# A change to a kernel

A Trainium2 kernel in Tile for eight cores. Each change is traced through the code before it is run; then its result is given, and at the end why.

## The inputs

From the reference program:

~~~python
D_MODEL = 1024
BATCH = 1
SEQ = 256
DEPTH = 2
D_RNN = 1408
RNN_BLOCKS = 16
RNN_BW = D_RNN // RNN_BLOCKS
CONV_WIDTH = 4
LRU_C = 8.0
N_HEADS = 16
HEAD_DIM = 64
N_KV_GROUPS = 4
HEADS_PER_GROUP = N_HEADS // N_KV_GROUPS
CMP_BLOCK = 32
CMP_STRIDE = 16
CMP_HIDDEN = 256
SEL_BLOCK = 64
N_SEL = 16
WINDOW = 512
Q_BLOCK = 128
SEL_Q_BLOCK = 32
FORCE_SCORE = 1.0e4
ROPE_THETA = 10000.0
NSA_IN = N_HEADS * HEAD_DIM + 6 * N_KV_GROUPS * HEAD_DIM + 3 * N_HEADS
D_FF = 3584
N_EXPERTS = 8
TOP_K = 2
RMS_EPS = 1e-6
kernel_name = "hybrid_rglru_nsa_moe_trunk"
_drawn_inputs = setup_float32
def setup_float32(seed: int = 0) -> dict:
    key = jax.random.key(0)
    ks = iter(jax.random.split(key, 40))
    n_a = (DEPTH + 1) // 2
    n_b = DEPTH // 2
    f32 = jnp.float32
    def nrm(shape, fan_in):
        return jax.random.normal(next(ks), shape, f32) * (fan_in ** -0.5)
    def small(shape, s=0.02):
        return jax.random.normal(next(ks), shape, f32) * s
    u = jax.random.uniform(next(ks), (n_a, D_RNN), f32, minval=0.9, maxval=0.999)
    s = u ** (1.0 / LRU_C)
    lam = jnp.log(s) - jnp.log1p(-s)
    return {
        "x": jax.random.normal(next(ks), (BATCH, SEQ, D_MODEL), f32),
        "norm_mix": 1.0 + small((DEPTH, D_MODEL), 0.05),
        "norm_ffn": 1.0 + small((DEPTH, D_MODEL), 0.05),
        "norm_final": 1.0 + small((D_MODEL,), 0.05),
        "lru_w_in": nrm((n_a, D_MODEL, 2 * D_RNN), D_MODEL),
        "lru_b_in": small((n_a, 2 * D_RNN)),
        "lru_conv_w": nrm((n_a, CONV_WIDTH, D_RNN), CONV_WIDTH),
        "lru_conv_b": small((n_a, D_RNN)),
        "lru_w_a": nrm((n_a, RNN_BLOCKS, RNN_BW, RNN_BW), RNN_BW),
        "lru_b_a": small((n_a, D_RNN), 0.1),
        "lru_w_i": nrm((n_a, RNN_BLOCKS, RNN_BW, RNN_BW), RNN_BW),
        "lru_b_i": small((n_a, D_RNN), 0.1),
        "lru_lambda": lam,
        "lru_w_out": nrm((n_a, D_RNN, D_MODEL), D_RNN),
        "lru_b_out": small((n_a, D_MODEL)),
        "nsa_w_in": nrm((n_b, D_MODEL, NSA_IN), D_MODEL),
        "nsa_cmp_pe": small((n_b, 2, CMP_BLOCK, HEAD_DIM), 0.1),
        "nsa_cmp_w1": nrm((n_b, 2, CMP_BLOCK * HEAD_DIM, CMP_HIDDEN), CMP_BLOCK * HEAD_DIM),
        "nsa_cmp_w2": nrm((n_b, 2, CMP_HIDDEN, HEAD_DIM), CMP_HIDDEN),
        "nsa_w_out": nrm((n_b, N_HEADS * HEAD_DIM, D_MODEL), N_HEADS * HEAD_DIM),
        "ffn_w_gate": nrm((n_a, D_MODEL, D_FF), D_MODEL),
        "ffn_w_up": nrm((n_a, D_MODEL, D_FF), D_MODEL),
        "ffn_w_down": nrm((n_a, D_FF, D_MODEL), D_FF),
        "moe_w_router": nrm((n_b, D_MODEL, N_EXPERTS), D_MODEL),
        "moe_w_gate": nrm((n_b, N_EXPERTS, D_MODEL, D_FF), D_MODEL),
        "moe_w_up": nrm((n_b, N_EXPERTS, D_MODEL, D_FF), D_MODEL),
        "moe_w_down": nrm((n_b, N_EXPERTS, D_FF, D_MODEL), D_FF),
    }
def setup_float32(seed=0):
    import zlib
    import numpy as np
    out = dict(_drawn_inputs(seed))
    spreads = {}
    factors = {}
    for name, (base, spread) in spreads.items():
        noise = np.random.default_rng([zlib.crc32(name.encode()), seed]).standard_normal(out[name].shape)
        drawn = base * np.exp(spread * noise) if base else spread * noise
        out[name] = __import__('jax').numpy.asarray(drawn.astype(out[name].dtype))
    for name, factor in factors.items():
        out[name] = (out[name] * factor).astype(out[name].dtype)
    return out
def setup_inputs():
    return {k: jnp.asarray(v).astype(jnp.bfloat16) for k, v in setup_float32(0).items()}
~~~

## The kernel

This version passes the check below. Parts that the changes do not touch are left out, as marked.

~~~python
import numpy as np
import ml_dtypes
from concourse import bass, mybir
BF = mybir.dt.bfloat16
F32 = mybir.dt.float32
AF = mybir.ActivationFunctionType
OP = mybir.AluOpType
AX = mybir.AxisListType
GROUPS = [list(range(8))]
CORES = ("core_a", "core_b", "hbm")
EPS = 1e-6
NEG = -1.0e30
CAP = 256
# ... lines 14 to 32 left out
C_ID, C_PERM, C_TRI, C_ONE, C_MASK, C_SEL, C_IOTA, C_CM, C_END = (
# ... lines 34 to 53 left out
    fr = 10000.0 ** (-np.arange(half, dtype=np.float32) / half)
# ... lines 55 to 60 left out
def kernel(tc, ins, outs):
    nc = tc.nc
    out = outs[0]
    V, S, T, G, D = nc.vector, nc.scalar, nc.tensor, nc.gpsimd, nc.sync
    pid = nc.partition_id()
    grp = nc.s_assert_within(pid >> 1, 0, 3, skip_runtime_bounds_check_because="partition_id is below 8")
    cb_np, tr_np = _consts()
    cbd = nc.inline_tensor(cb_np, name="cst_bf")
# ... lines 69 to 152 stand in the diff
        V.tensor_tensor(out=sp[:, 1], in0=lam, in1=sp[:, 0], op=OP.min)
        V.tensor_scalar(out=sp[:, 0], in0=sp[:, 0], scalar1=0.0, scalar2=None, op0=OP.max)
        S.activation(out=sp[:, 1], in_=sp[:, 1], func=AF.Exp)
        S.activation(out=sp[:, 1], in_=sp[:, 1], func=AF.Ln, bias=1.0)
        V.tensor_tensor(out=sp[:, 0], in0=sp[:, 0], in1=sp[:, 1], op=OP.add)
        V.tensor_scalar(out=sp[:, 2], in0=sp[:, 0], scalar1=4.0, scalar2=None, op0=OP.mult)
        V.tensor_scalar(out=sp[:, 3], in0=sp[:, 0], scalar1=-4.0, scalar2=None, op0=OP.mult)
        hb = fr.tile([88, 4], F32, name="hb")
        V.tensor_scalar(out=hb[:], in0=vec[:, 14:18], scalar1=0.5, scalar2=None, op0=OP.mult)
        diag = fr.tile([88, 2, 4, 88], BF, name="diag")
        for b in range(2):
            for k in range(4):
# ... lines 165 to 171 stand in the diff
                for k in range(4):
                    for j in range(2):
                        T.transpose(ptv[:, k, j, :], h[:, j, (4 * q + k) * 128:(4 * q + k + 1) * 128], ident)
                for k in range(4):
                    dk = 4 * q + k
                    src = pt[:, k * 256:(k + 1) * 256]
                    sc = gcol[:, gbase + dk:gbase + dk + 1]
                    if k % 2 == 0:
                        V.tensor_scalar(out=hT[:, dk, :], in0=src, scalar1=sc, scalar2=None, op0=OP.mult)
                    else:
                        S.activation(out=hT[:, dk, :], in_=src, func=AF.Copy, scale=sc)
            return hT
        def evac(dst, src, i):
            if i % 2 == 0:
                V.tensor_copy(out=dst, in_=src)
# ... lines 187 to 193 stand in the diff
                                                     rearrange="R (S p) f -> S (R p) f")
                cc.wait_inc(cc.sems[0], inc, acquire=[lf])
            for h in range(2):
                for j in range(2):
                    T.matmul(accs[h][0:64, :], cb[:, C_SEL + 64 * j:C_SEL + 64 * j + 64],
                             land[:, j, 512 * h:512 * h + 512], start=False, stop=(j == 1))
        def gather_rows(hown, name, dt=BF, width=1024):
# ... lines 201 to 209 left out
        def acc_init(hi, lo, bias):
            accs = [bank("acc%d" % h) for h in range(2)]
            for h in range(2):
                cs = slice(512 * h, 512 * h + 512)
                T.matmul(accs[h][0:64, :], ident[0:64, 0:64], hi[:, cs], start=True, stop=False)
                if lo is not None:
                    T.matmul(accs[h][0:64, :], ident[0:64, 0:64], lo[:, cs], start=False, stop=False)
                if bias is not None:
                    T.matmul(accs[h][0:64, :], cb[0:1, C_ONE:C_ONE + 64], bias[:, cs], start=False, stop=False)
            return accs
# ... lines 220 to 230 stand in the diff
            S.activation(out=dst[:, 512:1024], in_=accs[1][0:64, :], func=AF.Copy, scale=r)
        def split_hi_lo(accs):
            hi = wk.tile([64, 1024], BF, name="xhi")
            lo = wk.tile([64, 1024], BF, name="xlo")
            for h in range(2):
                cs = slice(512 * h, 512 * h + 512)
                V.tensor_copy(out=hi[:, cs], in_=accs[h][0:64, :])
                V.tensor_tensor(out=lo[:, cs], in0=accs[h][0:64, :], in1=hi[:, cs], op=OP.subtract)
            return hi, lo
        def boundary(part, accs, name):
            exchange_sum(part, accs)
            r = rstd_own(accs)
            hown = wk.tile([64, 1024], BF, name="hown")
            scale_rows(accs, r, hown)
# ... lines 245 to 316 stand in the diff
                    po = bank("po")
                    for k in range(kt):
                        T.matmul(po[:, :], lhs(k, j), rhs(k, h), start=(k == 0), stop=(k == kt - 1))
# ... lines 320 to 353 stand in the diff
        gt = fr.tile([128, 2, 2, 3], F32, name="gt")
        kT = fr.tile([64, 5, 256], BF, name="kT")
        cT = fr.tile([128, 2, 128], BF, name="cT")
# ... lines 357 to 370 stand in the diff
            V.tensor_tensor(out=t2[:, :, 0, :], in0=pav[:, :, 1, :], in1=sinb, op=OP.mult)
            V.tensor_tensor(out=t2[:, :, 1, :], in0=pav[:, :, 0, :], in1=sinb, op=OP.mult)
            qv = qk[:, j].rearrange("p (n s c) -> p n s c", n=5, s=2)
            V.tensor_tensor(out=qv[:, :, 0, :], in0=t1[:, :, 0, :], in1=t2[:, :, 0, :], op=OP.subtract)
            V.tensor_tensor(out=qv[:, :, 1, :], in0=t1[:, :, 1, :], in1=t2[:, :, 1, :], op=OP.add)
            pt = bankh("pt")
# ... lines 377 to 382 left out
            S.copy(out=kT[:, 3:5, 128 * j:128 * j + 128], in_=ptv[:, 3:5, :])
            for kv, o in ((0, 256), (1, 640)):
                V.tensor_copy(out=cT[0:64, kv, 64 * j:64 * j + 64], in_=pt[0:64, o:o + 64])
                S.copy(out=cT[64:128, kv, 64 * j:64 * j + 64], in_=pt[0:64, o + 64:o + 128])
        ph = bank("ph")
        phv = ph[:, 0:60].rearrange("p (c n) -> p c n", c=4)
# ... lines 389 to 395 stand in the diff
        hg = fr.tile([128, 4, 15], BF, name="hg")
        V.tensor_tensor(out=hx[:], in0=phv, in1=peb[:].unsqueeze(2).to_broadcast([128, 4, 15]), op=OP.add)
        V.tensor_tensor(out=ht[:], in0=hx[:], in1=hx[:], op=OP.mult)
        V.tensor_scalar(out=ht[:], in0=ht[:], scalar1=0.044715, scalar2=1.0, op0=OP.mult, op1=OP.add)
        V.tensor_tensor(out=ht[:], in0=ht[:], in1=hx[:], op=OP.mult)
        S.activation(out=ht[:], in_=ht[:], func=AF.Tanh, scale=0.7978845608028654)
        V.scalar_tensor_tensor(out=hg[:], in0=ht[:], scalar=1.0, in1=hx[:], op0=OP.add, op1=OP.mult)
# ... lines 403 to 406 left out
        for a in range(2):
            T.matmul(pvv[0:15, 0:64], hg[:, 2 + a, :], w2[:, 1, a, :], start=(a == 0), stop=(a == 1))
        kcT = fr.tile([64, 15], BF, name="kcT")
        vcc = fr.tile([15, 64], BF, name="vcc")
        S.activation(out=kcT[:], in_=pk[0:64, 0:15], func=AF.Copy, scale=0.5)
        S.activation(out=vcc[:], in_=pvv[0:15, 0:64], func=AF.Copy, scale=0.5)
# ... lines 413 to 424 stand in the diff
                pvw = pscore[:, 0:2 * K].rearrange("p (h k) -> p h k", h=2)
                msk = cb[:, C_MASK + 256 - K:C_MASK + 256].unsqueeze(1).to_broadcast([128, 2, K])
                T.matmul(pvw, ident, msk, start=True, stop=False)
                for h in range(2):
                    T.matmul(pvw[:, h, :], kT[:, h, q0], kT[:, 3 + br, 0:K], start=False, stop=(h == 1))
                V.tensor_reduce(out=mx[:, br, :], in_=pvw, axis=AX.X, op=OP.max)
                V.tensor_scalar(out=mx[:, br, :], in0=mx[:, br, :], scalar1=-0.125, scalar2=None, op0=OP.mult)
                for h in range(2):
                    S.activation(out=P[:, br, h, 0:K], in_=pvw[:, h, :], func=AF.Exp, scale=0.125,
                                 bias=mx[:, br, h:h + 1], accum_out=sm[:, br, h:h + 1])
            pc = bank("pc")
            pcv = pc[:, 0:30].rearrange("p (h k) -> p h k", h=2)
# ... lines 437 to 443 stand in the diff
            V.tensor_tensor(out=ec[:], in0=ec[:], in1=mx[:, 2, :].unsqueeze(2).to_broadcast([128, 2, 15]), op=OP.subtract)
            S.activation(out=ec[:], in_=ec[:], func=AF.Exp, scale=0.125)
            V.tensor_tensor(out=ec[:], in0=ec[:], in1=cm, op=OP.mult)
            V.tensor_reduce(out=sm[:, 2, :], in_=ec[:], axis=AX.X, op=OP.add)
            V.tensor_scalar(out=sm[:, 2, :], in0=sm[:, 2, :], scalar1=1e-30, scalar2=None, op0=OP.max)
            V.reciprocal(out=sm[:], in_=sm[:])
# ... lines 450 to 460 left out
            ptt = bankh("ptt")
            pttv = ptt[:].rearrange("p (t b h q) -> p t b h q", t=2, b=2, h=2)
            for t in range(j + 1):
                for br in range(2):
                    for h in range(2):
                        T.transpose(pttv[:, t, br, h, :], P[:, br, h, 128 * t:128 * t + 128], ident)
# ... lines 467 to 476 stand in the diff
            for t in range(j + 1):
                for br in range(2):
                    T.matmul(po[0:64, 0:256], vt[:, t, 64 + 64 * br:128 + 64 * br], PT[:, t, br, :],
                             start=False, stop=(t == j and br == 1))
            V.tensor_copy(out=oT[0:64, q0], in_=po[0:64, 0:128])
# ... lines 482 to 497 stand in the diff
        G.tensor_copy(out=hown[:, 512:1024], in_=h32[:, 512:1024])
        h3 = gather_rows(hown, "hfull")
        xhi, xlo = split_hi_lo(accs)
        accs = acc_init(xhi, xlo, None)
        pr = bank("pr")
        for k in range(8):
            T.transpose(pr[:, 64 * k:64 * k + 64], h32[:, 128 * k:128 * k + 128], id32[:])
        hT32 = sb.tile([128, 8, 64], F32, name="hT32")
# ... lines 506 to 511 left out
        V.tensor_copy(out=lg[:], in_=pl[0:64, 0:8])
        top = sb.tile([64, 8], F32, name="top")
        V.max(out=top[:], in_=lg[:])
        gm = sb.tile([64, 8], F32, name="gm")
        V.tensor_scalar(out=gm[:], in0=lg[:], scalar1=top[:, 1:2], scalar2=None, op0=OP.is_ge)
        V.tensor_scalar(out=lg[:], in0=lg[:], scalar1=top[:, 0:1], scalar2=None, op0=OP.subtract)
        S.activation(out=lg[:], in_=lg[:], func=AF.Exp)
        gs = sb.tile([64, 2], F32, name="gs")
        V.scalar_tensor_tensor(out=lg[:], in0=lg[:], scalar=1.0, in1=gm[:], op0=OP.mult, op1=OP.mult,
                               accum_out=gs[:, 0:1])
        V.reciprocal(out=gs[:, 1:2], in_=gs[:, 0:1])
        gown = sb.tile([64, 8], F32, name="gown")
        V.tensor_scalar(out=gown[:], in0=lg[:], scalar1=gs[:, 1:2], scalar2=None, op0=OP.mult)
        gall = gather_rows(gown, "gall", F32, 8)
        vpid = V.partition_id()
        ge = sb.tile([128, 2], F32, name="ge")
# ... lines 528 to 536 stand in the diff
        Pm = sb.tile([128, 2, CAP], BF, name="Pm")
        Pw = sb.tile([128, 2, CAP], BF, name="Pw")
        for j in range(2):
# ... lines 540 to 546 stand in the diff
                T.matmul(px[:, 0:CAP], h3[:, j, 128 * k:128 * k + 128], Pm[:, j], start=(j == 0), stop=(j == 1))
            sc = gcol[:, 24 + k:25 + k]
            if k % 2 == 0:
# ... lines 550 to 593 stand in the diff
        hf = wk.tile([64, 1024], BF, name="hfin")
        for h in range(2):
            cs = slice(512 * h, 512 * h + 512)
            V.scalar_tensor_tensor(out=hf[:, cs], in0=accs[h][0:64, :], scalar=r, in1=gfin[:, cs],
# ... lines 598 to 601 stand in the diff
~~~

## The check

Each version is built for the chip and then run in the instruction-level simulator with its race detector on. The run must end, and the outputs must be finite and agree with the reference within bounds. A version can fail by a data race, a semaphore race, a deadlock, NaN or inf, wrong values, a read of memory that it has not written, or a refusal by the build. The simulator fills memory that was never written with NaN and refuses most reads of bytes that still belong to an earlier tile. Tile gives a tile its slot at its first write; tiles of one tag take their slots in the order in which the code first writes them, while other ready work may be reordered; a deadlock over slots is found when the kernel is built.

## Change 1, to the kernel above

~~~diff
--- before.py
+++ after.py
@@ -69,84 +69,114 @@
     trd = nc.inline_tensor(tr_np, name="cst_tr")
     with tc.sbuf_pool(name="sb", bufs=1) as sb, \
          tc.psum_pool(name="ps", bufs=1) as pp, \
-         tc.sbuf_pool(name="wk", bufs=2) as wk:
+         tc.sbuf_pool(name="fr", bufs=1) as fctx, \
+         tc.sbuf_pool(name="ar", bufs=1, reuse_waits="tile") as ar, \
+         tc.sbuf_pool(name="wk", bufs=1) as wk:
         def bank(name="bk"):
             return pp.tile([128, 512], F32, name=name, tag="bank", bufs=8)
         def bankh(name="bh"):
             return pp.tile([128, 1024], BF, name=name, tag="bank", bufs=8)
-        frc = tc.sbuf_pool(name="fr", bufs=1)
-        fr = frc.__enter__()
-        xs = fr.tile([128, 2, 1024], BF, name="xs")
-        D.dma_start(out=xs[:], in_=ins["x"][0].rearrange("(j p) d -> p j d", p=128))
+        fr = fctx
+        slots = [None] * 16
+        def slot(i, name, n=4096, p=128):
+            t = ar.tile([128, 4096], BF, name=name, tag="s%d" % i, bufs=1)
+            return t[0:p, 0:n]
+        s0 = slot(0, "s0x")
+        xs = s0[:, 0:2048].rearrange("p (j d) -> p j d", j=2)
+        xn = s0[:, 2048:4096].rearrange("p (j d) -> p j d", j=2)
+        xv = ins["x"][0].rearrange("(j p) d -> p j d", p=128)
+        D.dma_start(out=xs[:, 0], in_=xv[:, 0])
+        D.dma_start(out=xs[:, 1], in_=xv[:, 1])
         cb = sb.tile([128, C_END], BF, name="cb")
         S.dma_start(out=cb[:], in_=cbd[:, :])
-        win = fr.tile([128, 8, 2, 176], BF, name="win")
+        s1 = slot(1, "s1win", 2816)
+        win = s1.rearrange("p (k s c) -> p k s c", k=8, s=2)
         wv = ins["lru_w_in"][0].rearrange("(k p) (s c) -> p k s c", p=128, s=2)
         for s in (1, 0):
             D.dma_start(out=win[:, :, s, :], in_=wv[:, :, s, bass.ds(pid * 176, 176)])
         rows = fr.tile([20, 88], BF, name="rows")
         biv = ins["lru_b_in"][0].rearrange("(s n c) -> s n c", s=2, c=88)
         for s in range(2):
-            S.dma_start(out=rows[2 * s:2 * s + 2, :], in_=biv[s, bass.ds(pid * 2, 2), :])
-        S.dma_start(out=rows[4:12, :], in_=ins["lru_conv_w"][0].rearrange("k (b c) -> (k b) c", c=88))
+            G.dma_start(out=rows[2 * s:2 * s + 2, :], in_=biv[s, bass.ds(pid * 2, 2), :])
+        G.dma_start(out=rows[4:12, :], in_=ins["lru_conv_w"][0].rearrange("k (b c) -> (k b) c", c=88))
         for i, nm in enumerate(("lru_conv_b", "lru_b_a", "lru_b_i", "lru_lambda")):
-            S.dma_start(out=rows[12 + 2 * i:14 + 2 * i, :], in_=ins[nm][0].rearrange("(b c) -> b c", c=88))
+            G.dma_start(out=rows[12 + 2 * i:14 + 2 * i, :], in_=ins[nm][0].rearrange("(b c) -> b c", c=88))
         nrow = fr.tile([32, 128], BF, name="nrow")
         S.dma_start(out=nrow[0:16, :], in_=ins["norm_mix"].rearrange("l (k p) -> (l k) p", p=128))
         S.dma_start(out=nrow[16:32, :], in_=ins["norm_ffn"].rearrange("l (k p) -> (l k) p", p=128))
         wai = fr.tile([88, 2, 2, 88], BF, name="wai")
-        S.dma_start(out=wai[:, 0], in_=ins["lru_w_a"][0].rearrange("b c d -> c b d"))
-        S.dma_start(out=wai[:, 1], in_=ins["lru_w_i"][0].rearrange("b c d -> c b d"))
+        G.dma_start(out=wai[:, 0], in_=ins["lru_w_a"][0].rearrange("b c d -> c b d"))
+        G.dma_start(out=wai[:, 1], in_=ins["lru_w_i"][0].rearrange("b c d -> c b d"))
         xown = fr.tile([64, 1024], BF, name="xown")
         G.memset(xown[:], 0.0)
-        D.dma_start(out=xown[0:16, :], in_=ins["x"][0, bass.ds(pid * 16, 16), :])
-        D.dma_start(out=xown[32:48, :], in_=ins["x"][0, bass.ds(pid * 16 + 128, 16), :])
+        G.dma_start(out=xown[0:16, :], in_=ins["x"][0, bass.ds(pid * 16, 16), :])
+        G.dma_start(out=xown[32:48, :], in_=ins["x"][0, bass.ds(pid * 16 + 128, 16), :])
         brow = fr.tile([1, 1024], BF, name="brow")
-        D.dma_start(out=brow[:], in_=ins["lru_b_out"][:, :])
-        wout = fr.tile([88, 2, 1024], BF, name="wout")
-        D.dma_start(out=wout[:], in_=ins["lru_w_out"][0].rearrange("(b c) d -> c b d", c=88))
-        fgu = fr.tile([128, 8, 2, 448], BF, name="fgu")
-        D.dma_start(out=fgu[:, :, 0, :], in_=ins["ffn_w_gate"][0].rearrange("(k p) f -> p k f", p=128))
-        D.dma_start(out=fgu[:, :, 1, :], in_=ins["ffn_w_up"][0].rearrange("(k p) f -> p k f", p=128))
-        fdn = fr.tile([112, 4, 1024], BF, name="fdn")
-        D.dma_start(out=fdn[:], in_=ins["ffn_w_down"][0].rearrange("(k p) d -> p k d", p=112))
-        nw = fr.tile([128, 8, 518], BF, name="nw")
+        G.dma_start(out=brow[:], in_=ins["lru_b_out"][:, :])
+        s2 = slot(2, "s2wo", 2048, 88)
+        wout = s2.rearrange("p (b d) -> p b d", b=2)
+        D.dma_start(out=wout, in_=ins["lru_w_out"][0].rearrange("(b c) d -> c b d", c=88))
+        fgu = [slot(5 + s, "fgu%d" % s, 3584).rearrange("p (k f) -> p k f", k=8) for s in range(2)]
+        D.dma_start(out=fgu[0], in_=ins["ffn_w_gate"][0].rearrange("(k p) f -> p k f", p=128))
+        D.dma_start(out=fgu[1], in_=ins["ffn_w_up"][0].rearrange("(k p) f -> p k f", p=128))
+        fdn = slot(7, "fdn", 4096, 112).rearrange("p (k d) -> p k d", k=4)
+        D.dma_start(out=fdn, in_=ins["ffn_w_down"][0].rearrange("(k p) d -> p k d", p=112))
+        nwa = slot(8, "nwa", 2560).rearrange("p (k c) -> p k c", k=8)
+        s9 = slot(9, "s9")
+        nwb = s9[:, 0:1584].rearrange("p (k c) -> p k c", k=8)
+        nwo = s9[:, 1584:2608]
+        w2 = s9[:, 2608:2864].rearrange("p (v a d) -> p v a d", v=2, a=2)
         niv = ins["nsa_w_in"][0].rearrange("(k p) c -> p k c", p=128)
-        D.dma_start(out=nw[:, :, 0:128], in_=niv[:, :, bass.ds(pid * 128, 128)])
-        D.dma_start(out=nw[:, :, 512:518], in_=niv[:, :, bass.ds(pid * 6 + 2560, 6)])
+        D.dma_start(out=nwa[:, :, 0:128], in_=niv[:, :, bass.ds(pid * 128, 128)])
+        D.dma_start(out=nwb[:, :, 192:198], in_=niv[:, :, bass.ds(pid * 6 + 2560, 6)])
         for i in range(6):
-            dst = 128 + 64 * (i // 2) + 192 * (i % 2)
-            D.dma_start(out=nw[:, :, dst:dst + 64],
-                        in_=niv[:, :, bass.ds(grp * 64 + 1024 + 256 * i, 64)])
+            dst = (nwa[:, :, 128 + 64 * (i // 2):192 + 64 * (i // 2)] if i % 2 == 0
+                   else nwb[:, :, 64 * (i // 2):64 * (i // 2) + 64])
+            D.dma_start(out=dst, in_=niv[:, :, bass.ds(grp * 64 + 1024 + 256 * i, 64)])
         tr = fr.tile([128, 2, 2, 32], F32, name="tr")
         D.dma_start(out=tr[:].rearrange("p a b c -> p (a b c)"), in_=trd[:, :])
-        w1 = fr.tile([128, 2, 16, 256], BF, name="w1")
+        w1 = []
         for kv in range(2):
-            D.dma_start(out=w1[:, kv], in_=ins["nsa_cmp_w1"][0, kv].rearrange("(m p) h -> p m h", p=128))
-        w2 = fr.tile([128, 2, 2, 64], BF, name="w2")
+            w1.append(slot(10 + kv, "w1_%d" % kv).rearrange("p (m h) -> p m h", m=16))
+            D.dma_start(out=w1[kv], in_=ins["nsa_cmp_w1"][0, kv].rearrange("(m p) h -> p m h", p=128))
         for kv in range(2):
             D.dma_start(out=w2[:, kv], in_=ins["nsa_cmp_w2"][0, kv].rearrange("(a p) d -> p a d", p=128))
         prow = fr.tile([32, 128], BF, name="prow")
         D.dma_start(out=prow[:], in_=ins["nsa_cmp_pe"][0].rearrange("v (m l) d -> (v m) (l d)", l=2))
-        nwo = fr.tile([128, 1024], BF, name="nwo")
-        D.dma_start(out=nwo[:], in_=ins["nsa_w_out"][0])
+        D.dma_start(out=nwo, in_=ins["nsa_w_out"][0])
         wr = sb.tile([128, 8, 8], BF, name="wr")
         D.dma_start(out=wr[:], in_=ins["moe_w_router"][0].rearrange("(k p) e -> p k e", p=128))
         gfin = sb.tile([64, 1024], BF, name="gfin")
         D.dma_start(out=gfin[:], in_=ins["norm_final"][:].partition_broadcast(64))
+        mviews = (ins["moe_w_gate"][0, 0].rearrange("(k p) f -> p k f", p=128),
+                  ins["moe_w_up"][0, 0].rearrange("(k p) f -> p k f", p=128),
+                  ins["moe_w_down"][0, 0].rearrange("(k p) d -> p k d", p=128))
+        mq = [(c, t) for c in range(7) for t in range(3)]
+        mw = {}
+        gatex = sb.tile([1, 8], BF, name="gatex")
+        def prefetch(sl, after=None):
+            if after is not None:
+                D.dma_start(out=gatex[:, 0:after.shape[-1]], in_=after)
+            for i in sl:
+                c, t = mq[len(mw)]
+                w = slot(i, "mw%d_%d" % (c, t))
+                if t < 2:
+                    w = w.rearrange("p (k f) -> p k f", k=8)
+                    D.dma_start(out=w, in_=mviews[t][:, :, 512 * c:512 * c + 512])
+                else:
+                    w = w.rearrange("p (k d) -> p k d", k=4)
+                    D.dma_start(out=w, in_=mviews[t][:, 4 * c:4 * c + 4, :])
+                mw[c, t] = w
         ident = cb[:, C_ID:C_ID + 128]
-        epst = sb.tile([128, 1], F32, name="epst")
-        G.memset(epst[:], EPS)
+        mhalf = sb.tile([128, 1], F32, name="mhalf")
+        G.memset(mhalf[:], -0.5)
         pv = bankh("pv")
         T.transpose(pv[0:88, 0:20], rows[:, :], ident[0:20, 0:20])
         T.transpose(pv[:, 32:64], nrow[:, :], ident[0:32, 0:32])
-        T.transpose(pv[:, 64:96], prow[:, :], ident[0:32, 0:32])
         vec = fr.tile([88, 20], F32, name="vec")
         V.tensor_copy(out=vec[:], in_=pv[0:88, 0:20])
         gcol = sb.tile([128, 32], F32, name="gcol")
         V.tensor_copy(out=gcol[:], in_=pv[:, 32:64])
-        pet = fr.tile([128, 32], BF, name="pet")
-        V.tensor_copy(out=pet[:], in_=pv[:, 64:96])
         lam = vec[:, 18:20]
         sp = fr.tile([88, 4, 2], F32, name="sp")
         V.tensor_scalar(out=sp[:, 0], in0=lam, scalar1=-1.0, scalar2=None, op0=OP.mult)
@@ -165,7 +195,7 @@
                 G.tensor_scalar(out=diag[:, b, k, :], in0=cb[0:88, C_ID:C_ID + 88],
                                 scalar1=vec[:, 4 + 2 * k + b:5 + 2 * k + b], scalar2=None, op0=OP.mult)
         def transpose_h(h, gbase, name):
-            hT = wk.tile([128, 8, 256], BF, name=name, tag="hT", bufs=2)
+            hT = wk.tile([128, 8, 256], BF, name=name, tag="hT", bufs=1)
             for q in range(2):
                 pt = bankh()
                 ptv = pt[:].rearrange("p (k j t) -> p k j t", k=4, j=2)
@@ -187,7 +217,7 @@
             else:
                 S.copy(out=dst, in_=src)
         def exchange_sum(part, accs):
-            land = wk.tile([128, 2, 1024], BF, name="land", tag="land", bufs=2)
+            land = wk.tile([128, 2, 1024], BF, name="land", tag="land", bufs=1)
             lf, pf = land[:].rearrange("p j f -> p (j f)"), part[:].rearrange("p j f -> p (j f)")
             with tc.collective(replica_groups=GROUPS, shared_outs=[lf], sems=1) as cc:
                 inc = cc.remote_dma_broadcast_einops(lf, pf, remote_sem=cc.sems[0],
@@ -220,11 +250,11 @@
         def rstd_own(accs):
             ss = wk.tile([64, 4], F32, name="ss")
             sq = wk.tile([64, 2, 512], BF, name="sq")
-            for h in range(2):
-                S.activation(out=sq[:, h], in_=accs[h][0:64, :], func=AF.Square, accum_out=ss[:, h:h + 1])
-            V.tensor_tensor(out=ss[:, 2:3], in0=ss[:, 0:1], in1=ss[:, 1:2], op=OP.add)
-            S.activation(out=ss[:, 2:3], in_=ss[:, 2:3], func=AF.Sqrt, scale=1.0 / 1024, bias=epst[0:64, :])
-            V.reciprocal(out=ss[:, 3:4], in_=ss[:, 2:3])
+            V.scalar_tensor_tensor(out=sq[:, 0], in0=accs[0][0:64, :], scalar=1.0 / 1024, in1=accs[0][0:64, :],
+                                   op0=OP.mult, op1=OP.mult, accum_out=ss[:, 0:1])
+            S.activation(out=sq[:, 1], in_=accs[1][0:64, :], func=AF.Square, scale=1.0 / 32, accum_out=ss[:, 1:2])
+            V.tensor_scalar(out=ss[:, 2:3], in0=ss[:, 0:1], scalar1=ss[:, 1:2], scalar2=EPS, op0=OP.add, op1=OP.add)
+            G.tensor_tensor(out=ss[:, 3:4], in0=ss[:, 2:3], in1=mhalf[0:64, :], op=OP.pow)
             return ss[:, 3:4]
         def scale_rows(accs, r, dst):
             V.tensor_scalar(out=dst[:, 0:512], in0=accs[0][0:64, :], scalar1=r, scalar2=None, op0=OP.mult)
@@ -245,72 +275,82 @@
             h = gather_rows(hown, "hfull")
             hi, lo = split_hi_lo(accs)
             return h, hi, lo
-        xn = fr.tile([128, 2, 1024], BF, name="xn")
         ss0 = fr.tile([128, 8], F32, name="ss0")
+        S.activation(out=xn[:, 0], in_=xs[:, 0], func=AF.Square, scale=1.0 / 32, accum_out=ss0[:, 0:1])
+        V.scalar_tensor_tensor(out=xn[:, 1], in0=xs[:, 1], scalar=1.0 / 1024, in1=xs[:, 1],
+                               op0=OP.mult, op1=OP.mult, accum_out=ss0[:, 1:2])
         for j in range(2):
-            S.activation(out=xn[:, j], in_=xs[:, j], func=AF.Square, accum_out=ss0[:, j:j + 1])
-        S.activation(out=ss0[:, 2:4], in_=ss0[:, 0:2], func=AF.Sqrt, scale=1.0 / 1024, bias=epst[:])
-        V.reciprocal(out=ss0[:, 4:6], in_=ss0[:, 2:4])
+            V.tensor_scalar(out=ss0[:, 2 + j:3 + j], in0=ss0[:, j:j + 1], scalar1=EPS, scalar2=None, op0=OP.add)
+            G.tensor_tensor(out=ss0[:, 4 + j:5 + j], in0=ss0[:, 2 + j:3 + j], in1=mhalf[:], op=OP.pow)
         for j in range(2):
             V.tensor_scalar(out=xn[:, j], in0=xs[:, j], scalar1=ss0[:, 4 + j:5 + j], scalar2=None, op0=OP.mult)
         hT = transpose_h(xn, 0, "hT0")
+        def bb(name):
+            return [bank(name + str(b))[0:88, 0:256] for b in range(2)]
+        def f2(name, dt=F32):
+            return [fr.tile([88, 256], dt, name=name + str(b)) for b in range(2)]
+        s3 = slot(3, "s3")
+        s4 = slot(4, "s4")
+        s3 = s3[0:88, :].bitcast(F32)
+        s4 = s4[0:88, :].bitcast(F32)
+        thr, thi, av, tz = [[s3[:, 512 * i + 256 * b:512 * i + 256 * b + 256] for b in range(2)] for i in range(4)]
+        m2, gx, gt2, hs = [[s4[:, 512 * i + 256 * b:512 * i + 256 * b + 256] for b in range(2)] for i in range(4)]
+        xrp = [fr.tile([88, 259], BF, name="xrp%d" % b) for b in range(2)]
+        xc, yT = f2("xc", BF), f2("yT", BF)
+        for b in range(2):
+            G.memset(xrp[b][:, 0:3], 0.0)
+        psX, psG, psC = [None] * 2, [None] * 2, [None] * 2
+        psR, psI = [None] * 2, [None] * 2
+        def proj_in(s, b):
+            ps = bank("psP%d%d" % (s, b))[0:88, 0:256]
+            for k in range(8):
+                T.matmul(ps, win[:, k, s, 88 * b:88 * b + 88], hT[:, k, :], start=(k == 0), stop=(k == 7))
+            return ps
+        def conv(b):
+            ps = bank("psC%d" % b)[0:88, 0:256]
+            for k in range(4):
+                T.matmul(ps, diag[:, b, k, :], xrp[b][:, k:k + 256], start=(k == 0), stop=(k == 3))
+            V.tensor_scalar(out=xc[b][:], in0=ps, scalar1=vec[:, 12 + b:13 + b], scalar2=None, op0=OP.add)
+        def gates(b):
+            ps = bank("psRI%d" % b)
+            for g in range(2):
+                T.matmul(ps[0:88, 256 * g:256 * g + 256], wai[:, g, b, :], xc[b][:], start=True, stop=True)
+            S.activation(out=thr[b], in_=ps[0:88, 0:256], func=AF.Tanh, scale=0.5, bias=hb[:, b:b + 1])
+            S.activation(out=av[b], in_=thr[b], func=AF.Exp, scale=sp[:, 3, b:b + 1], bias=sp[:, 3, b:b + 1])
+            S.activation(out=tz[b], in_=thr[b], func=AF.Tanh, scale=sp[:, 2, b:b + 1], bias=sp[:, 2, b:b + 1])
+            S.activation(out=thi[b], in_=ps[0:88, 256:512], func=AF.Tanh, scale=0.5, bias=hb[:, 2 + b:3 + b])
+            V.tensor_tensor(out=m2[b], in0=av[b], in1=av[b], op=OP.mult)
+            V.scalar_tensor_tensor(out=m2[b], in0=m2[b], scalar=1.0, in1=tz[b], op0=OP.add, op1=OP.mult)
+            V.scalar_tensor_tensor(out=thi[b], in0=thi[b], scalar=1.0, in1=xc[b][:], op0=OP.add, op1=OP.mult)
+        def gelu_pre(b, ps):
+            V.tensor_scalar(out=gx[b], in0=ps, scalar1=vec[:, b:b + 1], scalar2=None, op0=OP.add)
+            G.tensor_tensor(out=gt2[b], in0=gx[b], in1=gx[b], op=OP.mult)
+            G.tensor_scalar(out=gt2[b], in0=gt2[b], scalar1=0.044715, scalar2=1.0, op0=OP.mult, op1=OP.add)
+            G.tensor_tensor(out=gt2[b], in0=gt2[b], in1=gx[b], op=OP.mult)
+        for b in range(2):
+            ps = proj_in(1, b)
+            V.tensor_scalar(out=xrp[b][:, 3:259], in0=ps, scalar1=vec[:, 2 + b:3 + b], scalar2=None, op0=OP.add)
+            if b == 1:
+                conv(0)
+        gelu_pre(0, proj_in(0, 0))
+        conv(1)
+        gates(0)
+        gelu_pre(1, proj_in(0, 1))
+        gates(1)
         accs = acc_init(xown, None, brow)
-        psX, psG = bank("psX"), bank("psG")
-        for s, ps in ((1, psX), (0, psG)):
-            for b in range(2):
-                for k in range(8):
-                    T.matmul(ps[0:88, 256 * b:256 * b + 256], win[:, k, s, 88 * b:88 * b + 88], hT[:, k, :],
-                             start=(k == 0), stop=(k == 7))
-        xrp = fr.tile([88, 2, 259], BF, name="xrp")
-        G.memset(xrp[:], 0.0)
-        gate = fr.tile([88, 2, 256], BF, name="gate")
         for b in range(2):
-            V.tensor_scalar(out=xrp[:, b, 3:259], in0=psX[0:88, 256 * b:256 * b + 256],
-                            scalar1=vec[:, 2 + b:3 + b], scalar2=None, op0=OP.add)
-        psC = bank("psC")
+            S.activation(out=gt2[b], in_=gt2[b], func=AF.Tanh, scale=0.7978845608028654)
+            G.tensor_scalar(out=gt2[b], in0=gt2[b], scalar1=1.0, scalar2=None, op0=OP.add)
+            G.tensor_tensor(out=gt2[b], in0=gt2[b], in1=gx[b], op=OP.mult)
         for b in range(2):
-            for k in range(4):
-                T.matmul(psC[0:88, 256 * b:256 * b + 256], diag[:, b, k, :], xrp[:, b, k:k + 256],
-                         start=(k == 0), stop=(k == 3))
+            S.activation(out=tz[b], in_=m2[b], func=AF.Sqrt)
         for b in range(2):
-            S.activation(out=gate[:, b], in_=psG[0:88, 256 * b:256 * b + 256], func=AF.Gelu_apprx_tanh,
-                         bias=vec[:, b:b + 1])
-        xc = fr.tile([88, 2, 256], BF, name="xc")
-        for b in range(2):
-            V.tensor_scalar(out=xc[:, b], in0=psC[0:88, 256 * b:256 * b + 256],
-                            scalar1=vec[:, 12 + b:13 + b], scalar2=None, op0=OP.add)
-        psR, psI = bank("psR"), bank("psI")
-        for g, ps in ((0, psR), (1, psI)):
-            for b in range(2):
-                T.matmul(ps[0:88, 256 * b:256 * b + 256], wai[:, g, b, :], xc[:, b], start=True, stop=True)
-        thr = fr.tile([88, 2, 256], F32, name="thr")
-        thi = fr.tile([88, 2, 256], F32, name="thi")
-        av = fr.tile([88, 2, 256], F32, name="av")
-        tz = fr.tile([88, 2, 256], F32, name="tz")
-        for b in range(2):
-            S.activation(out=thr[:, b], in_=psR[0:88, 256 * b:256 * b + 256], func=AF.Tanh, scale=0.5,
-                         bias=hb[:, b:b + 1])
-        for b in range(2):
-            S.activation(out=av[:, b], in_=thr[:, b], func=AF.Exp, scale=sp[:, 3, b:b + 1], bias=sp[:, 3, b:b + 1])
-            S.activation(out=tz[:, b], in_=thr[:, b], func=AF.Tanh, scale=sp[:, 2, b:b + 1], bias=sp[:, 2, b:b + 1])
-        for b in range(2):
-            S.activation(out=thi[:, b], in_=psI[0:88, 256 * b:256 * b + 256], func=AF.Tanh, scale=0.5,
-                         bias=hb[:, 2 + b:3 + b])
-        m2 = fr.tile([88, 2, 256], F32, name="m2")
-        V.tensor_tensor(out=m2[:], in0=av[:], in1=av[:], op=OP.mult)
-        V.scalar_tensor_tensor(out=m2[:], in0=m2[:], scalar=1.0, in1=tz[:], op0=OP.add, op1=OP.mult)
-        mm = fr.tile([88, 2, 256], F32, name="mm")
-        S.activation(out=mm[:], in_=m2[:], func=AF.Sqrt)
-        G.memset(mm[:, :, 0:1], 1.0)
-        V.scalar_tensor_tensor(out=thi[:], in0=thi[:], scalar=1.0, in1=xc[:], op0=OP.add, op1=OP.mult)
-        V.scalar_tensor_tensor(out=m2[:], in0=mm[:], scalar=0.5, in1=thi[:], op0=OP.mult, op1=OP.mult)
-        hs = fr.tile([88, 2, 256], F32, name="hs")
-        yT = fr.tile([88, 2, 256], BF, name="yT")
-        for b in range(2):
-            V.tensor_tensor_scan(out=hs[:, b], data0=av[:, b], data1=m2[:, b], initial=0.0, op0=OP.mult, op1=OP.add)
-            V.tensor_tensor(out=yT[:, b], in0=hs[:, b], in1=gate[:, b], op=OP.mult)
+            V.memset(tz[b][:, 0:1], 1.0)
+            V.scalar_tensor_tensor(out=m2[b], in0=tz[b], scalar=0.25, in1=thi[b], op0=OP.mult, op1=OP.mult)
+            V.tensor_tensor_scan(out=hs[b], data0=av[b], data1=m2[b], initial=0.0, op0=OP.mult, op1=OP.add)
+            V.tensor_tensor(out=yT[b][:], in0=hs[b], in1=gt2[b], op=OP.mult)
         def out_proj(kt, lhs, rhs, name):
-            part = wk.tile([128, 2, 1024], BF, name="part", tag="part", bufs=2)
+            part = wk.tile([128, 2, 1024], BF, name="part", tag="part", bufs=1)
             n = 0
             for j in range(2):
                 for h in range(2):
@@ -320,34 +360,40 @@
                     evac(part[:, j, 512 * h:512 * h + 512], po[:, :], n)
                     n += 1
             return part
-        part = out_proj(2, lambda k, j: yT[:, k, 128 * j:128 * j + 128],
+        part = out_proj(2, lambda k, j: yT[k][:, 128 * j:128 * j + 128],
                         lambda k, h: wout[:, k, 512 * h:512 * h + 512], "p0")
         h1, xhi, xlo = boundary(part, accs, "b0")
         hT = transpose_h(h1, 16, "hT1")
+        prefetch((12, 13, 14, 15), hT[0:1, 0, 0:8])
         accs = acc_init(xhi, xlo, None)
         act = fr.tile([112, 4, 256], BF, name="act")
         for m in range(4):
             pg = bank("pg")
             for s in range(2):
                 for k in range(8):
-                    T.matmul(pg[0:112, 256 * s:256 * s + 256], fgu[:, k, s, 112 * m:112 * m + 112], hT[:, k, :],
+                    T.matmul(pg[0:112, 256 * s:256 * s + 256], fgu[s][:, k, 112 * m:112 * m + 112], hT[:, k, :],
                              start=(k == 0), stop=(k == 7))
-            sl = wk.tile([112, 256], F32, name="sl")
+            sl = wk.tile([112, 256], F32, name="sl", bufs=2)
             S.activation(out=sl[:], in_=pg[0:112, 0:256], func=AF.Silu)
             V.tensor_tensor(out=act[:, m], in0=sl[:], in1=pg[0:112, 256:512], op=OP.mult)
         part = out_proj(4, lambda k, j: act[:, k, 128 * j:128 * j + 128],
                         lambda k, h: fdn[:, k, 512 * h:512 * h + 512], "p1")
         h2, xhi, xlo = boundary(part, accs, "b1")
+        pv = bankh("pvp")
+        T.transpose(pv[:, 0:32], prow[:, :], ident[0:32, 0:32])
+        pet = fr.tile([128, 32], BF, name="pet")
+        V.tensor_copy(out=pet[:], in_=pv[:, 0:32])
         ppe = bank("ppe")
         for kv in range(2):
             for a in range(2):
                 c = 2 * kv + a
                 for m in range(16):
-                    T.matmul(ppe[:, c:c + 1], w1[:, kv, m, 128 * a:128 * a + 128], pet[:, 16 * kv + m:16 * kv + m + 1],
+                    T.matmul(ppe[:, c:c + 1], w1[kv][:, m, 128 * a:128 * a + 128], pet[:, 16 * kv + m:16 * kv + m + 1],
                              start=(m == 0), stop=(m == 15))
         peb = fr.tile([128, 4], F32, name="peb")
         V.tensor_copy(out=peb[:], in_=ppe[:, 0:4])
         hT = transpose_h(h2, 8, "hT2")
+        prefetch((0, 1, 2, 3, 4, 5, 6, 7), hT[0:1, 0, 0:8])
         accs = acc_init(xhi, xlo, None)
         qk = fr.tile([128, 2, 320], BF, name="qk")
         vt = fr.tile([128, 2, 192], BF, name="vt")
@@ -357,14 +403,14 @@
         for j in range(2):
             pa, pb = bank("pa"), bank("pb")
             for k in range(8):
-                T.matmul(pa[:, 0:320], hT[:, k, 128 * j:128 * j + 128], nw[:, k, 0:320], start=(k == 0), stop=(k == 7))
+                T.matmul(pa[:, 0:320], hT[:, k, 128 * j:128 * j + 128], nwa[:, k, :], start=(k == 0), stop=(k == 7))
             for k in range(8):
-                T.matmul(pb[:, 0:198], hT[:, k, 128 * j:128 * j + 128], nw[:, k, 320:518], start=(k == 0), stop=(k == 7))
+                T.matmul(pb[:, 0:198], hT[:, k, 128 * j:128 * j + 128], nwb[:, k, :], start=(k == 0), stop=(k == 7))
             S.copy(out=vt[:, j], in_=pb[:, 0:192])
             S.activation(out=gt[:, j].rearrange("p a b -> p (a b)"), in_=pb[:, 192:198], func=AF.Tanh, scale=0.5)
             pav = pa[:, 0:320].rearrange("p (n s c) -> p n s c", n=5, s=2)
-            t1 = wk.tile([128, 5, 2, 32], F32, name="t1")
-            t2 = wk.tile([128, 5, 2, 32], F32, name="t2")
+            t1 = wk.tile([128, 5, 2, 32], F32, name="t1", bufs=2)
+            t2 = wk.tile([128, 5, 2, 32], F32, name="t2", bufs=2)
             cosb = tr[:, j, 0, :].unsqueeze(1).unsqueeze(1).to_broadcast([128, 5, 2, 32])
             sinb = tr[:, j, 1, :].unsqueeze(1).to_broadcast([128, 5, 32])
             V.tensor_tensor(out=t1[:], in0=pav, in1=cosb, op=OP.mult)
@@ -389,7 +435,7 @@
         for kv in range(2):
             for a in range(2):
                 for m in range(16):
-                    T.matmul(phv[:, 2 * kv + a, :], w1[:, kv, m, 128 * a:128 * a + 128],
+                    T.matmul(phv[:, 2 * kv + a, :], w1[kv][:, m, 128 * a:128 * a + 128],
                              cT[:, kv, m:m + 113:8], start=(m == 0), stop=(m == 15))
         hx = fr.tile([128, 4, 15], F32, name="hx")
         ht = fr.tile([128, 4, 15], F32, name="ht")
@@ -413,12 +459,12 @@
         oT = fr.tile([128, 256], BF, name="oT")
         for j in range(2):
             K = 128 * (j + 1)
-            mx = wk.tile([128, 3, 2], F32, name="mx")
-            sm = wk.tile([128, 3, 2], F32, name="sm")
-            wt = wk.tile([128, 3, 2], F32, name="wt")
-            P = wk.tile([128, 2, 2, 256], BF, name="P")
-            Pc = wk.tile([128, 2, 16], BF, name="Pc")
-            ec = wk.tile([128, 2, 15], F32, name="ec")
+            mx = wk.tile([128, 3, 2], F32, name="mx", bufs=2)
+            sm = wk.tile([128, 3, 2], F32, name="sm", bufs=2)
+            wt = wk.tile([128, 3, 2], F32, name="wt", bufs=2)
+            P = wk.tile([128, 2, 2, 256], BF, name="P", bufs=2)
+            Pc = wk.tile([128, 2, 16], BF, name="Pc", bufs=2)
+            ec = wk.tile([128, 2, 15], F32, name="ec", bufs=2)
             q0 = slice(128 * j, 128 * j + 128)
             for br in range(2):
                 pscore = bank("psc")
@@ -437,7 +483,7 @@
             for h in range(2):
                 T.matmul(pcv[:, h, :], kT[:, h, q0], kcT[:], start=True, stop=True)
             cm = cb[:, C_CM + 16 * j:C_CM + 16 * j + 15].unsqueeze(1).to_broadcast([128, 2, 15])
-            mneg = wk.tile([128, 2, 15], F32, name="mneg")
+            mneg = wk.tile([128, 2, 15], F32, name="mneg", bufs=2)
             V.tensor_scalar(out=mneg[:], in0=cm, scalar1=-1.0, scalar2=-NEG, op0=OP.add, op1=OP.mult)
             V.tensor_tensor(out=ec[:], in0=pcv, in1=mneg[:], op=OP.add)
             V.tensor_reduce(out=mx[:, 2, :], in_=ec[:], axis=AX.X, op=OP.max)
@@ -467,10 +513,10 @@
             ptc = bankh("ptc")
             for h in range(2):
                 T.transpose(ptc[0:15, 128 * h:128 * h + 128], Pc[:, h, 0:15], ident)
-            PT = wk.tile([128, 2, 2, 256], BF, name="PT")
+            PT = wk.tile([128, 2, 2, 256], BF, name="PT", bufs=2)
             for t in range(j + 1):
                 evac(PT[:, t].rearrange("p b q -> p (b q)"), ptt[:, 512 * t:512 * t + 512], t)
-            PTc = wk.tile([15, 256], BF, name="PTc")
+            PTc = wk.tile([15, 256], BF, name="PTc", bufs=2)
             V.tensor_copy(out=PTc[:], in_=ptc[0:15, 0:256])
             po = bank("pov")
             T.matmul(po[0:64, 0:256], vcc[:], PTc[:], start=True, stop=False)
@@ -482,16 +528,13 @@
             S.copy(out=oT[64:128, q0], in_=po[0:64, 128:256])
         part = out_proj(1, lambda k, j: oT[:, 128 * j:128 * j + 128],
                         lambda k, h: nwo[:, 512 * h:512 * h + 512], "p2")
-        frc.__exit__(None, None, None)
-        mwc = tc.sbuf_pool(name="mw", bufs=1, reuse_waits="tile")
-        mw = mwc.__enter__()
         wr32 = sb.tile([128, 8, 8], F32, name="wr32")
         V.tensor_tensor(out=wr32[:], in0=wr[:], in1=gcol[:, 24:32].unsqueeze(2).to_broadcast([128, 8, 8]), op=OP.mult)
         id32 = sb.tile([64, 64], F32, name="id32")
         V.tensor_copy(out=id32[:], in_=ident[0:64, 0:64])
         exchange_sum(part, accs)
         r = rstd_own(accs)
-        h32 = sb.tile([64, 1024], F32, name="h32")
+        h32 = sb.tile([128, 1024], F32, name="h32", tag="h32")[0:64, :]
         scale_rows(accs, r, h32)
         hown = wk.tile([64, 1024], BF, name="hown")
         V.tensor_copy(out=hown[:, 0:512], in_=h32[:, 0:512])
@@ -528,9 +571,18 @@
         V.tensor_copy(out=ge[:].unsqueeze(2), in_=gall[:, :, bass.ds(vpid, 1)])
         mk = sb.tile([128, 2], BF, name="mk")
         V.tensor_scalar(out=mk[:], in0=ge[:], scalar1=0.0, scalar2=None, op0=OP.is_gt)
+        prefetch((10, 11), mk[0:1, :])
         pps = bank("pps")
         T.matmul(pps[:, 0:2], cb[:, C_TRI:C_TRI + 128], mk[:], start=True, stop=False, skip_group_check=True)
-        T.matmul(pps[:, 1:2], cb[:, C_ONE:C_ONE + 128], mk[:, 0:1], start=False, stop=True, skip_group_check=True)
+        T.matmul(pps[:, 1:2], cb[:, C_ONE:C_ONE + 128], mk[:, 0:1], start=False, stop=False, skip_group_check=True)
+        for j in range(2):
+            T.matmul(pps[:, 4:5], cb[:, C_ONE:C_ONE + 128], mk[:, j:j + 1], start=(j == 0), stop=(j == 1),
+                     skip_group_check=True)
+        cnt = sb.tile([1, 1], mybir.dt.int32, name="cnt")
+        V.tensor_scalar(out=cnt[:], in0=pps[0:1, 4:5], scalar1=1.0, scalar2=None, op0=OP.max)
+        ntok = T.value_load(cnt[0:1, 0:1], min_val=1, max_val=256)
+        shr = T.shape_register(0)
+        T.move_shape([shr], [[(1, ntok)]])
         ps1 = sb.tile([128, 2], F32, name="ps1")
         V.tensor_tensor(out=ps1[:], in0=pps[:, 0:2], in1=mk[:], op=OP.mult)
         V.tensor_scalar(out=ps1[:], in0=ps1[:], scalar1=-1.0, scalar2=None, op0=OP.add)
@@ -540,7 +592,7 @@
             V.tensor_scalar(out=Pm[:, j], in0=cb[:, C_IOTA:C_IOTA + CAP], scalar1=ps1[:, j:j + 1], scalar2=None,
                             op0=OP.is_equal)
             V.tensor_scalar(out=Pw[:, j], in0=Pm[:, j], scalar1=ge[:, j:j + 1], scalar2=None, op0=OP.mult)
-        xg = sb.tile([128, 8, CAP], BF, name="xg")
+        xg = wk.tile([128, 8, 256], BF, name="xg", tag="hT", bufs=1)
         for k in range(8):
             px = bank("px")
             for j in range(2):
@@ -550,44 +602,55 @@
                 V.tensor_scalar(out=xg[:, k], in0=px[:, 0:CAP], scalar1=sc, scalar2=None, op0=OP.mult)
             else:
                 S.activation(out=xg[:, k], in_=px[:, 0:CAP], func=AF.Copy, scale=sc)
-        NT = CAP // 128
-        PwT = sb.tile([128, NT, 256], BF, name="PwT")
-        for n in range(NT):
+        PwT = sb.tile([128, 2, 256], BF, name="PwT")
+        for n in range(2):
             pw = bankh("pw")
             for j in range(2):
                 T.transpose(pw[:, 128 * j:128 * j + 128], Pw[:, j, 128 * n:128 * n + 128], ident)
             V.tensor_copy(out=PwT[:, n], in_=pw[:, 0:256])
-        gw = ins["moe_w_gate"][0, 0].rearrange("(k p) f -> p k f", p=128)
-        uw = ins["moe_w_up"][0, 0].rearrange("(k p) f -> p k f", p=128)
-        dw = ins["moe_w_down"][0, 0].rearrange("(k p) d -> p k d", p=128)
-        pd = [[bank("pd") for h in range(2)] for n in range(NT)]
+        pdT = [bank("pdT%d" % i) for i in range(4)]
+        pgs = [bank("pgm%d" % i) for i in range(2)]
+        for i in range(2):
+            V.memset(pgs[i][:], 0.0)
+        for i in range(4):
+            V.memset(pdT[i][:], 0.0)
+        ams = [slot(8 + i, "am%d" % i, 3584).rearrange("p (m n) -> p m n", m=14) for i in range(2)]
+        def am(f):
+            return ams[f // 14][:, f % 14, :]
+        def down(c):
+            wd = mw[c, 2]
+            for d in range(8):
+                o = pdT[d // 2][:, 256 * (d % 2):256 * (d % 2) + 256].shape_from_register(shr)
+                for m in range(4):
+                    T.matmul(o, wd[:, m, 128 * d:128 * d + 128], am(4 * c + m).shape_from_register(shr),
+                             start=False, stop=(c == 6 and m == 3), skip_group_check=True)
+        free = {}
         for c in range(7):
-            wg = mw.tile([128, 8, 512], BF, name="wg", bufs=2)
-            wu = mw.tile([128, 8, 512], BF, name="wu", bufs=2)
-            wd = mw.tile([128, 4, 1024], BF, name="wd", bufs=2)
-            D.dma_start(out=wg[:], in_=gw[:, :, 512 * c:512 * c + 512])
-            D.dma_start(out=wu[:], in_=uw[:, :, 512 * c:512 * c + 512])
-            D.dma_start(out=wd[:], in_=dw[:, 4 * c:4 * c + 4, :])
-            am = mw.tile([128, 4, CAP], BF, name="am", bufs=2)
             for m in range(4):
-                pg = bank("pgm")
-                for s, w in ((0, wg), (1, wu)):
+                pg = pgs[m % 2]
+                for s in range(2):
+                    o = pg[:, 256 * s:256 * s + 256].shape_from_register(shr)
                     for k in range(8):
-                        T.matmul(pg[:, 256 * s:256 * s + CAP], w[:, k, 128 * m:128 * m + 128], xg[:, k],
-                                 start=(k == 0), stop=(k == 7))
-                sl = mw.tile([128, CAP], F32, name="slm", bufs=2)
-                S.activation(out=sl[:], in_=pg[:, 0:CAP], func=AF.Silu)
-                V.tensor_tensor(out=am[:, m], in0=sl[:], in1=pg[:, 256:256 + CAP], op=OP.mult)
-            for n in range(NT):
-                for m in range(4):
-                    for h in range(2):
-                        T.matmul(pd[n][h][:], am[:, m, 128 * n:128 * n + 128], wd[:, m, 512 * h:512 * h + 512],
-                                 start=(c == 0 and m == 0), stop=(c == 6 and m == 3))
-        ob = sb.tile([128, NT, 1024], BF, name="ob")
-        for n in range(NT):
-            for h in range(2):
-                evac(ob[:, n, 512 * h:512 * h + 512], pd[n][h][:], h)
-        part = out_proj(NT, lambda k, j: PwT[:, k, 128 * j:128 * j + 128],
+                        T.matmul(o, mw[c, s][:, k, 128 * m:128 * m + 128], xg[:, k, :].shape_from_register(shr),
+                                 start=(k == 0), stop=(k == 7), skip_group_check=True)
+                sl = wk.tile([128, 256], F32, name="slm", bufs=2)
+                S.activation(out=sl[:], in_=pg[:, 0:256], func=AF.Silu)
+                V.tensor_tensor(out=am(4 * c + m), in0=sl[:], in1=pg[:, 256:512], op=OP.mult)
+            if c > 0:
+                down(c - 1)
+            if c < 3:
+                prefetch(((12, 13), (14, 15, 0), (1, 2))[c])
+        down(6)
+        obT = sb.tile([128, 8, 256], BF, name="obT")
+        for i in range(4):
+            evac(obT[:, 2 * i:2 * i + 2].rearrange("p d n -> p (d n)"), pdT[i][:], i)
+        ob = sb.tile([128, 2, 1024], BF, name="ob", tag="h32")
+        for n in range(2):
+            po = bankh("pob")
+            for d in range(8):
+                T.transpose(po[:, 128 * d:128 * d + 128], obT[:, d, 128 * n:128 * n + 128], ident)
+            evac(ob[:, n], po[:], n)
+        part = out_proj(2, lambda k, j: PwT[:, k, 128 * j:128 * j + 128],
                         lambda k, h: ob[:, k, 512 * h:512 * h + 512], "p3")
         exchange_sum(part, accs)
         r = rstd_own(accs)
@@ -598,4 +661,3 @@
                                    op0=OP.mult, op1=OP.mult)
         hh = gather_rows(hf, "hfull")
         D.dma_start(out=out[0].rearrange("(j p) d -> p j d", p=128), in_=hh[:])
-        mwc.__exit__(None, None, None)
~~~

### Trace

1. Hunks in order.
- Pools: `fr` becomes a pool open to the end; new pool `ar` with tags s0..s15, each `[128, 4096]` bf16; `wk` default bufs 2 to 1.
- Loads: xs, xn, win, wout, fgu, fdn, nw, w1, w2, nwo move into slots 0, 1, 2, 5 to 11; some small loads go to queue G. `prefetch` and `mq` are new; `epst` gives way to `mhalf`.
- hT, land and part go to bufs=1.
- `rstd_own`: Vector squares half 0, Scalar squares half 1, then GpSimd pow.
- Opening norm: same pattern on SBUF. The recurrent block is split per b, with fp32 scratch in slots 3 and 4 and gelu by hand.
- fgu, w1, nwa, nwb indexing; `pet` moves later; attention tiles get explicit bufs=2.
- h32 widened under tag h32; the `mw` pool goes.
- Token count, register `ntok`, shape register; xg in tag hT.
- Expert loop transposed: pdT (4 banks), pgs (2 banks), am in slots 8 and 9, obT, ob in tag h32.

2. Do the weight slots line up? `mq` has 21 entries. Prefetch 12..15 takes (0,0),(0,1),(0,2),(1,0). Prefetch 0..7 takes (1,1),(1,2),(2,0),(2,1),(2,2),(3,0),(3,1),(3,2). Prefetch 10,11 takes (4,0),(4,1). Trip c=0 takes 12,13 for (4,2),(5,0), after the c=0 gate and up matmuls. Trip c=1 takes 14,15,0 for (5,1),(5,2),(6,0): `down(0)` has read (0,2), and trip 1 has read (1,0) and (1,1). Trip c=2 takes 1,2 for (6,1),(6,2), after `down(1)` and the trip 2 gate. 4+8+2+2+3+2 = 21. No slot waits on a later reader, so no cycle through queue D.

3. Are slots 0 to 7 dead at the second prefetch? fgu and fdn were last read before `boundary(part, accs, "b1")`, and the recurrent scratch before that. Slots 8 and 9 hold nwa, nwb, nwo and w2; `am` is first written after part "p2". The order holds.

4. Can land with one buffer be overwritten by a peer's next exchange? Each exchange is followed by a `gather_rows` whose payload depends on accs, hence on the matmuls reading land. The next part is computed from all gathered rows. A peer cannot send again before this core has read land.

5. PSUM banks in the expert loop: accs 2, pdT 4, pgs 2 make 8 of 8. The px and pw tiles are finished earlier, and no bank is requested until pob, when pgs is released. Filled exactly, without a cycle.

6. Accumulation in pdT. `V.memset(pdT[i][:], 0.0)` and then every matmul uses start=False. The Trainium skill's PSUM page allows this on trn2: adding onto zero and overwriting agree. In pgs, start=True on half 1 clears the bits of half 0 after half 0 has ended. Columns past ntok keep the memset zero, so Silu sees finite data. In pps, the start=True on column 4 follows the finished sums in columns 0 and 1 and clears bits only. These hold.

7. Opening norm: `in0=xs[:, 1]`, `in1=xs[:, 1]`, both SBUF at partition 0, output in SBUF. mhalf is written by `G.memset(mhalf[:], -0.5)`, and the GpSimd pow operands are all SBUF. Legal by memory.

8. Now `rstd_own`: `V.scalar_tensor_tensor(out=sq[:, 0], in0=accs[0][0:64, :], scalar=1.0 / 1024, in1=accs[0][0:64, :], ...)`. Where are the operands? accs comes from `bank(...)`, a `pp.tile` in PSUM. Both tensor inputs are therefore in PSUM. Is that permitted? The Trainium skill's PSUM page says a VectorE instruction may take at most one tensor input from PSUM, and that a second is read as zeros with no error. The listed exceptions are pointer scalars and two match pairs; this is neither. Naming the same bytes twice does not make one operand. The old code squared on ScalarE with one input. Elsewhere, `in0=sl[:], in1=pg[...]` and the lo subtraction have one PSUM input each.

9. Consequence of step 8. A builder that checks the rule refuses the instruction at the first call, in boundary b0. If it were let through with hardware behaviour, ss[:, 0] would be 0, the mean square would keep only half 1, and r would be about 1.41 times too large in every norm that calls it, the router's among them, giving wrong values. Only a build and simulator that ignore the rule give the intended number.

10. Space. All pools are open together, so bytes per partition are added, small tiles rounded to 32.
- ar: 16 x 8192 = 131072.
- fr: rows 192, nrow 256, wai 704, xown and brow 4096, tr 512, prow 256, vec, sp, hb 160, diag 1408, ss0 32, xrp 1088, xc and yT 2048, act 2048, pet and peb 96, qk 1280, vt 768, gt 64, kT 2560, cT 512, hx, ht, hg 640, kcT and vcc 160, oT 512: 19392.
- wk: hT, land, part, hfull 16384; ss 32; sq 2048; xhi and xlo 4096; hown 2048; gall 64; sl 2048; t1 and t2 5120; mx, sm, wt 192; P 4096; Pc, ec, mneg 640; PT 4096; PTc 1024; slm 2048; hfin 2048: 45984.
- sb: cb about 2368 (C_END is in left-out lines), wr 128, gfin 2048, gatex and mhalf 64, gcol 128, wr32 and id32 512, h32/ob 4096, hT32 2048, small router tiles 288, Pm, Pw, PwT 3072, obT 4096: 18848.

11. Sum: 131072 + 19392 + 45984 + 18848 = 215296. The Trainium skill's SBUF page gives about 208 KiB usable, 212992 bytes. The sum is 2304 above it. The hfull tile and C_END sit in left-out lines; a tag shared there could remove up to 4096. This is therefore a second suspicion, not a certainty, and it would also end in the build.

12. Remaining new pieces. `cnt` is at least 1 through the max and is written before `value_load`. gatex takes 8 and then 2 columns of bf16, matching its sources. `ob` takes tag h32 at 4096 bytes, the same size, after the last h32 reader. xg takes tag hT after hT2's last matmul. `V.memset(tz[b][:, 0:1], 1.0)` follows the Sqrt and precedes its reader. obT and pdT agree: 8 x 256 columns over 4 banks. All close.

13. Weighing: slot order, collectives, banks and accumulation hold. Two findings stand. `rstd_own` hands VectorE two PSUM tensor inputs on every schedule, and the SBUF total appears a little over the usable size. Both meet the build first; wrong values are the fallback if the operand rule is only modelled in execution. The forecast is that the build refuses this version.

Verdict before the run: the build refuses it (chance of passing: 33 in 100).

### Result

The version was refused by the build.

~~~text
AssertionError: scalar_tensor_tensor: in0 and in1 cannot both be in PSUM; an instruction reads at most one non-scalar input from PSUM (copy one to SBUF first)
~~~

## Trying a fix

Step 8 found it. The message's `scalar_tensor_tensor` is the one in `rstd_own`: its `in0` and `in1` are both `accs[0][0:64, :]`, two inputs from PSUM where one is allowed. ScalarE squares the half with one input; `scale=1.0 / 32`, squared, keeps the factor 1/1024.

~~~diff
--- before.py
+++ after.py
@@ -251,6 +251,5 @@
             ss = wk.tile([64, 4], F32, name="ss")
             sq = wk.tile([64, 2, 512], BF, name="sq")
-            V.scalar_tensor_tensor(out=sq[:, 0], in0=accs[0][0:64, :], scalar=1.0 / 1024, in1=accs[0][0:64, :],
-                                   op0=OP.mult, op1=OP.mult, accum_out=ss[:, 0:1])
+            S.activation(out=sq[:, 0], in_=accs[0][0:64, :], func=AF.Square, scale=1.0 / 32, accum_out=ss[:, 0:1])
             S.activation(out=sq[:, 1], in_=accs[1][0:64, :], func=AF.Square, scale=1.0 / 32, accum_out=ss[:, 1:2])
             V.tensor_scalar(out=ss[:, 2:3], in0=ss[:, 0:1], scalar1=ss[:, 1:2], scalar2=EPS, op0=OP.add, op1=OP.add)
~~~

Each half now enters one activation as its only tensor input, and the two sums still add to the mean square. No other printed Vector instruction has two PSUM inputs. The patch adds no tile. The main risk is hidden behind the first message: the trace's SBUF total of 215296 bytes against 212992, which rests on left-out lines. The register shapes of the expert loop are a smaller one. A pass is slightly favoured. Chance of passing: 57 in 100.

The patched version was refused by the build.

~~~text
ValueError: Not enough space for pool "wk" with 44.90625 kb per partition, max_allocated=0 in MemoryType.SB. There was 42.5 kb per partition left
Pool allocated at kernel.py:74
~~~

### A second try, on top of the first

The first fault is gone, and the build now reaches one that it hid, the suspicion of step 11. The message says that pool `wk` needs 44.90625 kb per partition, which is the trace's 45984 bytes, and that 42.5 kb, 43520 bytes, is left. It is 2464 bytes short. The change keeps `fr`, `ar` and `sb` open beside `wk`, so all four add up; formerly `fr` closed before the expert weights. The default of one buffer in `wk` is overridden by `bufs=2` on the attention tiles. A repair has to free at least 2464 bytes. `P` and `PT` each take 2048 bytes per buffer, so one buffer each frees 4096. The second trip can wait: its tiles' earlier readers, the transposes and the `po` matmuls, come first in the code.

~~~diff
--- before.py
+++ after.py
@@ -462,5 +462,5 @@
             sm = wk.tile([128, 3, 2], F32, name="sm", bufs=2)
             wt = wk.tile([128, 3, 2], F32, name="wt", bufs=2)
-            P = wk.tile([128, 2, 2, 256], BF, name="P", bufs=2)
+            P = wk.tile([128, 2, 2, 256], BF, name="P", bufs=1)
             Pc = wk.tile([128, 2, 16], BF, name="Pc", bufs=2)
             ec = wk.tile([128, 2, 15], F32, name="ec", bufs=2)
@@ -513,5 +513,5 @@
             for h in range(2):
                 T.transpose(ptc[0:15, 128 * h:128 * h + 128], Pc[:, h, 0:15], ident)
-            PT = wk.tile([128, 2, 2, 256], BF, name="PT", bufs=2)
+            PT = wk.tile([128, 2, 2, 256], BF, name="PT", bufs=1)
             for t in range(j + 1):
                 evac(PT[:, t].rearrange("p b q -> p (b q)"), ptt[:, 512 * t:512 * t + 512], t)
~~~

`wk` falls from 45984 to 41888 bytes, 1632 under the 43520 left. Waiting for the first trip's `P` and `PT` closes no cycle, since their readers need only banks whose tiles are first written before the second trip's. No pool is opened after `wk`, so the space fault should be closed. What remains untested is the run itself: the shape registers over memset PSUM and the single `land`, `part` and `hfull` buffers across cores. The trace found these sound, so a pass is likelier. Chance of passing: 70 in 100.

The patched version passed the check.

The run confirms that both faults are gone and that the single `P` and `PT` buffers neither deadlock nor race in the simulator; the patched version was not run on a chip. The patches cure. Given up are the split of the squares between VectorE and ScalarE in `rstd_own`, which the opening norm keeps, and the second buffers of `P` and `PT`, so the second attention trip has to wait for those two tiles. The second try's account of the readers of `P` rests in part on lines 450 to 460, which are left out; the run covers them. One buffer each for `t1` and `t2` would free 2560 bytes instead, 96 above the shortfall, untested.

## Why change 1 failed

Two rules decide the case. The first is in the message and on the PSUM page of the Trainium skill: a VectorE instruction takes at most one tensor input from PSUM. An immediate does not count, but the same slice named twice counts twice. The twin instruction on `xs[:, 1]` passes, because `xs` is a view of an SBUF slot. Before the change both halves were squared on ScalarE, with one tensor input each.

The second is the space rule: pools that are open together add up in each partition, and a pool takes the size of each tag times its buffers. Before the change the pool of expert weights opened only after `fr` had closed, so those two never had to fit side by side. The first fault stopped the build before it came to place the pools, and so hid this one.

On a chip. The build refuses this version, so no program exists and nothing reaches a chip.

The trace in hindsight. The forecast of a refusal was right. Step 8 decided it, by tracing `accs` back to `bank(...)` and applying the one-PSUM-input limit to both operands. The result settles step 9's alternative: the builder checks the rule and does not let the instruction through.

Step 11 was right as well, though it called its finding a suspicion. With the operands mended, the build refused the layout. The sum of step 10 for `wk` was exact. The shortfall came to 2464 bytes, 160 more than step 11's 2304, a difference that likely comes from left-out lines or from the rounded usable size.

To carry over. When a square or product of an accumulator moves from ScalarE to a two-input VectorE instruction, trace each tensor input to its pool. If both come from PSUM, even as the same slice, the build refuses it. When pools that used to follow each other are held open together, add up their bytes too: the first refusal can hide a second.
